# A change to a kernel

A Trainium2 kernel in Tile for eight cores. Each change is traced through the code before it is run; then its result is given, and at the end why.

## The inputs

From the reference program:

~~~python
D_MODEL = 1024
BATCH = 1
SEQ = 512
DEPTH = 1
N_MIXERS = 2
EPS = 1e-6
POOL_WINDOWS = (2, 4, 8, 16)
POOL_GROUPS = 4
POOL_GC = D_MODEL // POOL_GROUPS
MLSTM_HEADS = 8
MLSTM_DV = D_MODEL // MLSTM_HEADS
MLSTM_DQK = MLSTM_DV // 2
QK_W = MLSTM_HEADS * MLSTM_DQK
V_W = MLSTM_HEADS * MLSTM_DV
IN_W = 2 * QK_W + 2 * V_W + 2 * MLSTM_HEADS
CONV_K = 4
CHUNK = 64
N_GROUPS = 4
EXPERTS_PER_GROUP = 4
N_EXPERTS = N_GROUPS * EXPERTS_PER_GROUP
TOP_K = 2
D_FF_EXPERT = D_MODEL // 2
N_POOL = (DEPTH + N_MIXERS - 1) // N_MIXERS
N_MLSTM = DEPTH // N_MIXERS
kernel_name = "hybrid_pool_mlstm_hmoe"
_drawn_inputs = setup_float32
def setup_float32(seed: int = 0) -> dict:
    key = jax.random.key(0)
    ks = jax.random.split(key, 20)
    D = D_MODEL
    f32 = jnp.float32
    nrm = lambda k, shape, s: jax.random.normal(k, shape, f32) * s
    b_f = (jnp.tile(jnp.linspace(3.0, 6.0, MLSTM_HEADS, dtype=f32)[None], (N_MLSTM, 1))
           + nrm(ks[8], (N_MLSTM, MLSTM_HEADS), 0.1))
    return {
        "x": nrm(ks[0], (BATCH, SEQ, D), 1.0),
        "mix_norm": 1.0 + nrm(ks[1], (DEPTH, D), 0.02),
        "pool_w": nrm(ks[2], (N_POOL, POOL_GROUPS, POOL_GC, POOL_GC), POOL_GC ** -0.5),
        "pool_scale": 1.0 + nrm(ks[3], (N_POOL, D), 0.02),
        "w_in": nrm(ks[4], (N_MLSTM, D, IN_W), D ** -0.5),
        "conv_w": nrm(ks[5], (N_MLSTM, CONV_K, 2 * QK_W), CONV_K ** -0.5),
        "conv_b": nrm(ks[6], (N_MLSTM, 2 * QK_W), 0.01),
        "gate_bias_i": nrm(ks[7], (N_MLSTM, MLSTM_HEADS), 0.01),
        "gate_bias_f": b_f,
        "head_norm": 1.0 + nrm(ks[9], (N_MLSTM, V_W), 0.02),
        "w_out": nrm(ks[10], (N_MLSTM, V_W, D), V_W ** -0.5),
        "ffn_norm": 1.0 + nrm(ks[11], (DEPTH, D), 0.02),
        "w_group_router": nrm(ks[12], (DEPTH, D, N_GROUPS), D ** -0.5),
        "b_group_router": nrm(ks[13], (DEPTH, N_GROUPS), 0.01),
        "w_expert_router": nrm(ks[14], (DEPTH, D, N_EXPERTS), D ** -0.5),
        "b_expert_router": nrm(ks[15], (DEPTH, N_EXPERTS), 0.01),
        "w_gate": nrm(ks[16], (DEPTH, N_EXPERTS, D, D_FF_EXPERT), D ** -0.5),
        "w_up": nrm(ks[17], (DEPTH, N_EXPERTS, D, D_FF_EXPERT), D ** -0.5),
        "w_down": nrm(ks[18], (DEPTH, N_EXPERTS, D_FF_EXPERT, D), D_FF_EXPERT ** -0.5),
        "final_norm": 1.0 + nrm(ks[19], (D,), 0.02),
    }
def setup_float32(seed=0):
    import zlib
    import numpy as np
    out = dict(_drawn_inputs(seed))
    spreads = {}
    factors = {'b_group_router': 7.232,
     'b_expert_router': 19.464,
     'final_norm': 8.014,
     'pool_scale': 3.102,
     'ffn_norm': 3.166}
    for name, (base, spread) in spreads.items():
        noise = np.random.default_rng([zlib.crc32(name.encode()), seed]).standard_normal(out[name].shape)
        drawn = base * np.exp(spread * noise) if base else spread * noise
        out[name] = __import__('jax').numpy.asarray(drawn.astype(out[name].dtype))
    for name, factor in factors.items():
        out[name] = (out[name] * factor).astype(out[name].dtype)
    return out
def setup_inputs():
    return {k: jnp.asarray(v).astype(jnp.bfloat16) for k, v in setup_float32(0).items()}
~~~

## The kernel

This version passes the check below.

~~~python
import numpy as np
from concourse import bass, mybir
from concourse.libnrt import PhysicalAddress, logical_to_physical_core_id
from concourse.kernels.custom_comms.operand import get_peer_info
ALL = ("core_a", "core_b", "hbm")
BF = mybir.dt.bfloat16
F32 = mybir.dt.float32
ALU = mybir.AluOpType
ACTF = mybir.ActivationFunctionType
AX = mybir.AxisListType
POOL = mybir.EngineType.Pool
G8 = [list(range(8))]
D = 1024
T = 512
WINDOWS = (2, 4, 8, 16)
E = 96
ROWS = 32
EPS = 1e-6
def input_shard_spec():
    return {}
def _phys(arm, r):
    lg = arm.logical - arm.logical % 8 + r
    p = logical_to_physical_core_id(lg, arm.node_id_4, trn_type="TRN2")
    return PhysicalAddress.from_phys(p % 128, node_id=arm.node_id_4)
def _peer(arm, r):
    return get_peer_info(arm.pa, _phys(arm, r))
def _incs(arm, senders):
    return sum(
        bin(get_peer_info(_phys(arm, r), arm.pa).peer_dma_mask).count("1") for r in senders
    )
def _pool_matrix():
    b = np.zeros((2, 80, 4, 64), np.float32)
    for first in range(2):
        base = 0 if first == 0 else 64
        for gi, w in enumerate(WINDOWS):
            for t in range(64):
                cnt = min(base + t + 1, w)
                for dt in range(w):
                    src = t - dt
                    if src >= 0:
                        b[first, src, gi, t] += 1.0 / cnt
                    elif first == 1:
                        b[first, 80 + src, gi, t] += 1.0 / cnt
                b[first, t, gi, t] -= 1.0
    sel = np.zeros((2, 80, 64), np.float32)
    sel[0, 0:64] = np.eye(64)
    sel[1, 16:80] = np.eye(64)
    b = b.reshape(2, 80, 256)
    b[1] = np.concatenate([b[1, 64:80], b[1, 0:64]], 0)
    return np.concatenate([b, sel], 2).reshape(2 * 80, 320)
def _consts_bf():
    c = np.zeros((128, 608), np.float32)
    c[:, 0:128] = np.triu(np.ones((128, 128)), 1)
    c[:, 128:256] = 1.0
    c[:, 256:352] = np.arange(1, 97)[None, :]
    c[:, 352:608] = (np.arange(2)[:, None, None] * 16 + np.zeros((1, 8, 1)) + np.arange(16)[None, None, :]).reshape(1, 256)
    return c
def kernel(tc, ins, outs):
    import ml_dtypes
    nc = tc.nc
    out = outs[0][0]
    V, A, P, PE = nc.vector, nc.scalar, nc.gpsimd, nc.tensor
    x = ins["x"][0]
    cbf_d = nc.inline_tensor(_consts_bf().astype(ml_dtypes.bfloat16), name="cbf_d")
    id_d = nc.inline_tensor(np.eye(128).astype(ml_dtypes.bfloat16), name="id_d")
    b_d = nc.inline_tensor(_pool_matrix(), name="b_d")
    pid = nc.sync.partition_id()
    with tc.sbuf_pool(name="sb", bufs=1) as sb, tc.psum_pool(name="ps", bufs=1) as ps, tc.manual_schedule():
        def bank(i, shape, dt, name):
            return ps.tile(shape, dt, name=name, tag=f"b{i}")
        epst = sb.tile([128, 1], F32, name="epst")
        wz = sb.tile([128, 512], BF, name="wz")
        xts = sb.tile([128, 8, 128], BF, name="xts")
        dummy = sb.tile([1, 1], F32, name="dummy")
        V.memset(wz[:], 1.0)
        V.memset(epst[:], EPS)
        V.memset(xts[:, :, 80:128], 0.0)
        vpid = nc.vector.partition_id()
        dmb = [None]
        def warm(n, b=7):
            if not n:
                return
            if dmb[0] is None or dmb[0][0] != b:
                dmb[0] = (b, bank(b, [128, 512], F32, f"dmb{b}"))
            for _ in range(n):
                PE.matmul(dmb[0][1][:], lhsT=wz[:, 0:128], rhs=wz[:], start=True, stop=True)
        ident_t = sb.tile([128, 128], BF, name="ident")
        A.dma_start(ident_t[:], id_d[:, :])
        ident = ident_t[:]
        pw = [sb.tile([128, 4, 256], BF, name=f"pw{h}") for h in range(2)]
        def ld_pw(q, h):
            q.dma_start(pw[h][:], ins["pool_w"][0][2 * h:2 * h + 2].rearrange("g (k p) d -> p (g k) d", p=128))
        ld_pw(A, 0)
        A.activation(dummy[:], epst[0:1, :], ACTF.Sqrt)
        vecs = sb.tile([24, 128], BF, name="vecs")
        wrg = sb.tile([8, 128, 4], BF, name="wrg")
        rb = sb.tile([64, 20], BF, name="rb")
        wr = sb.tile([128, 8, 20], BF, name="wr")
        P.dma_start(wrg[:], ins["w_group_router"][0].rearrange("(k p) e -> k p e", p=128))
        P.dma_start(vecs[0:8, :], ins["ffn_norm"][0].rearrange("(k p) -> k p", p=128))
        P.dma_start(vecs[8:16, :], ins["pool_scale"][0].rearrange("(k p) -> k p", p=128))
        P.dma_start(vecs[16:24, :], ins["mix_norm"][0].rearrange("(k p) -> k p", p=128))
        P.dma_start(rb[:, 0:4], ins["b_group_router"][0:1, :].to_broadcast([64, 4]))
        P.dma_start(rb[:, 4:20], ins["b_expert_router"][0:1, :].to_broadcast([64, 16]))
        notfirst = (pid + 7) // 8
        xt = sb.tile([80, D], BF, name="xt")
        nc.sync.dma_start(xt[:], x[bass.ds((pid * 64 + 433 - notfirst * 16) % 433, 80), :])
        nc.sync.dma_start(wr[:, :, 4:20], ins["w_expert_router"][0].rearrange("(k p) e -> p k e", p=128))
        b_sb = sb.tile([80, 320], F32, name="b_sb")
        nc.sync.dma_start(b_sb[:], b_d[bass.ds(notfirst * 80, 80), :])
        ld_pw(nc.sync, 1)
        scb = sb.tile([128, D], BF, name="scb")
        nc.sync.dma_start(scb[:], ins["pool_scale"][0:1, :].to_broadcast([128, D]))
        cbf = sb.tile([128, 608], BF, name="cbf")
        nc.sync.dma_start(cbf[:], cbf_d[:, :])
        ffnb = sb.tile([64, D], BF, name="ffnb")
        nc.sync.dma_start(ffnb[:], ins["ffn_norm"][0:1, :].to_broadcast([64, D]))
        ustrict = cbf[:, 0:128]
        ones = cbf[:, 128:256]
        iotae = cbf[:, 256:352]
        iotas = cbf[:, 352:608]
        wg_d, wu_d, wd_d = ins["w_gate"][0], ins["w_up"][0], ins["w_down"][0]
        wg = [[sb.tile([128, 4, 512], BF, name=f"wg{e}{h}") for h in range(2)] for e in range(2)]
        wu = [[sb.tile([128, 4, 512], BF, name=f"wu{e}{h}") for h in range(2)] for e in range(2)]
        wd = [[sb.tile([128, 4, 512], BF, name=f"wd{e}{h}") for h in range(2)] for e in range(2)]
        e0 = pid * 2
        def ldw(t, src):
            nc.sync.dma_start(t[:], src.rearrange("(k p) f -> p k f", p=128))
        def ldh(t, src, h):
            ldw(t[h], src[h * 512:(h + 1) * 512, :])
        ldh(wg[0], wg_d[bass.ds(e0, 1)][0], 0)
        ldh(wg[0], wg_d[bass.ds(e0, 1)][0], 1)
        ldh(wu[0], wu_d[bass.ds(e0, 1)][0], 0)
        ldh(wu[0], wu_d[bass.ds(e0, 1)][0], 1)
        ldh(wg[1], wg_d[bass.ds(e0 + 1, 1)][0], 0)
        PIECES = ((0, 512), (512, 256), (768, 256))
        QUART = ((0, 0), (0, 256), (1, 0), (2, 0))
        xin = [sb.tile([128, 2, 512], BF, name=f"xin{h}") for h in range(2)]
        msk = sb.tile([128, 2, 16], BF, name="msk")
        win = sb.tile([128, 2, 16], BF, name="win")
        yret = [sb.tile([128, 2, n], BF, name=f"yret{o}") for o, n in PIECES]
        fin = [sb.tile([64, 8, 256], BF, name=f"fin{h}") for h in range(4)]
        def rsq(dst, a, b, c):
            if c is not None:
                V.tensor_scalar(b, b, c, None, op0=ALU.add)
            A.activation(dst, a, ACTF.Sqrt, bias=b)
            V.reciprocal(dst, dst)
        warm(6)
        junk = sb.tile([128, 512], BF, name="junk")
        junk2 = sb.tile([128, 512], BF, name="junk2")
        ssx = sb.tile([80, 2], F32, name="ssx")
        rx = sb.tile([80, 1], F32, name="rx")
        bp = sb.tile([80, 320], BF, name="bp")
        bpf = sb.tile([80, 256], F32, name="bpf")
        A.activation(junk[0:80, :], xt[:, 0:512], ACTF.Square, scale=1 / 32, accum_out=ssx[:, 0:1])
        V.scalar_tensor_tensor(junk2[0:80, :], xt[:, 512:1024], 1 / 1024, xt[:, 512:1024],
                               op0=ALU.mult, op1=ALU.mult, accum_out=ssx[:, 1:2])
        V.tensor_scalar(ssx[:, 1:2], ssx[:, 1:2], EPS, None, op0=ALU.add)
        A.activation(rx[:], ssx[:, 0:1], ACTF.Sqrt, bias=ssx[:, 1:2])
        pwt = [sb.tile([128, 4, 256], BF, name=f"pwt{h}") for h in range(2)]
        pwp = [bank(1 + hh, [128, 4, 256], BF, f"pwp{hh}") for hh in range(2)]
        def tr_pw(hh):
            for gd in range(4):
                g2, dd = gd // 2, gd % 2
                for kk in range(2):
                    PE.transpose(pwp[hh][:, gd, kk * 128:(kk + 1) * 128],
                                 pw[hh][:, g2 * 2 + kk, dd * 128:(dd + 1) * 128], ident)
        w1v = sb.tile([128, 2, 8, 20], F32, name="w1v")
        whl = sb.tile([128, 2, 8, 40], BF, name="whl")
        vc = sb.tile([128, 3, 8], F32, name="vc")
        mixc = vc[:, 2, :]
        tr_pw(0)
        vep = bank(3, [128, 3, 8], BF, "vep")
        wrp = bank(6, [128, 4, 8], BF, "wrp")
        PE.transpose(vep[:].rearrange("p a b -> p (a b)"), vecs[:], ident[0:24, 0:24])
        for e in range(4):
            PE.transpose(wrp[:, e, :], wrg[:, :, e], ident[0:8, 0:8])
        xtp = bank(0, [128, 8, 80], BF, "xtp")
        for k in range(8):
            PE.transpose(xtp[:, k, :], xt[:, k * 128:(k + 1) * 128], ident[0:80, 0:80])
        V.tensor_copy(vc[:], vep[:])
        V.tensor_copy(bp[:, 256:320], b_sb[:, 256:320])
        V.tensor_tensor(vc[:, 1, :], vc[:, 1, :], vc[:, 0, :], op=ALU.mult)
        V.tensor_copy(wr[:, :, 0:4], wrp[:].rearrange("p e k -> p k e"))
        V.reciprocal(rx[:], rx[:])
        A.copy(pwt[0][:], pwp[0][:])
        A.copy(xts[:, :, 0:80], xtp[:])
        hps = [bank(4 + h, [64, 512], F32, f"hps{h}") for h in range(2)]
        ssh = sb.tile([64, 2], F32, name="ssh")
        rh = sb.tile([64, 1], F32, name="rh")
        for h in range(2):
            PE.matmul(hps[h][:], lhsT=bp[:, 256:320], rhs=xt[:, h * 512:(h + 1) * 512], start=True, stop=False)
        tr_pw(1)
        A.copy(pwt[1][:], pwp[1][:])
        V.tensor_tensor(w1v[:, 1], wr[:], vc[:, 1, :].unsqueeze(2).to_broadcast([128, 8, 20]), op=ALU.mult)
        V.tensor_scalar(bp[:, 0:256], b_sb[:, 0:256], rx[:], None, op0=ALU.mult)
        V.tensor_copy(whl[:, 1, :, 0:20], w1v[:, 1])
        V.tensor_tensor(w1v[:, 0], wr[:], vc[:, 0, :].unsqueeze(2).to_broadcast([128, 8, 20]), op=ALU.mult)
        V.tensor_tensor(whl[:, 1, :, 20:40], w1v[:, 1], whl[:, 1, :, 0:20], op=ALU.subtract)
        V.tensor_copy(whl[:, 0, :, 0:20], w1v[:, 0])
        A.activation(bpf[:], b_sb[:, 0:256], ACTF.Copy, scale=rx[:])
        pws = [sb.tile([128, 2, 2, 256], BF, name=f"pws{h}") for h in range(2)]
        scb4 = scb[:].rearrange("p (g d) -> p g d", g=4).unsqueeze(2).to_broadcast([128, 4, 2, 256])
        def mk_pws(eng, h):
            eng.tensor_tensor(pws[h][:], pw[h][:].rearrange("p (g k) d -> p g k d", k=2),
                              scb4[:, 2 * h:2 * h + 2], op=ALU.mult)
        mk_pws(P, 0)
        ptp = bank(3, [128, 8, 64], F32, "ptp")
        for k in range(8):
            PE.matmul(ptp[:, k, :], lhsT=xt[:, k * 128:(k + 1) * 128],
                      rhs=bp[:, (k // 2) * 64:(k // 2 + 1) * 64], start=True, stop=True)
        pts = sb.tile([128, 8, 64], BF, name="pts")
        V.tensor_tensor(pts[:], ptp[:], mixc.unsqueeze(2).to_broadcast([128, 8, 64]), op=ALU.mult)
        mk_pws(V, 1)
        V.tensor_tensor(whl[:, 0, :, 20:40], w1v[:, 0], whl[:, 0, :, 0:20], op=ALU.subtract)
        warm(2)
        def mix(h):
            for g2 in range(2):
                for kk in range(2):
                    PE.matmul(hps[h][:, g2 * 256:(g2 + 1) * 256], lhsT=pts[:, (h * 2 + g2) * 2 + kk, :],
                              rhs=pws[h][:, g2, kk, :], start=False, stop=(g2 == 1 and kk == 1))
            A.activation(junk[0:64, :], hps[h][:], ACTF.Square, scale=1 / 32, accum_out=ssh[:, h:h + 1])
        mps = bank(6, [128, 8, 20], F32, "mps")
        for g in range(4):
            for kk in range(2):
                n = 0
                for dd in range(2):
                    for w in range(2):
                        PE.matmul(mps[:, g * 2 + kk, :],
                                  lhsT=pwt[g // 2][:, (g % 2) * 2 + dd, kk * 128:(kk + 1) * 128],
                                  rhs=whl[:, 1, g * 2 + dd, 20 * w:20 * w + 20], start=(n == 0), stop=(n == 3))
                        n += 1
        mix(1)
        mix(0)
        w2 = sb.tile([128, 8, 20], F32, name="w2")
        w2hl = sb.tile([128, 8, 40], BF, name="w2hl")
        V.tensor_tensor(w2[:], mps[:], mixc.unsqueeze(2).to_broadcast([128, 8, 20]), op=ALU.mult)
        V.tensor_copy(w2hl[:, :, 0:20], w2[:])
        V.tensor_tensor(w2hl[:, :, 20:40], w2[:], w2hl[:, :, 0:20], op=ALU.subtract)
        V.tensor_scalar(ssh[:, 1:2], ssh[:, 1:2], EPS, None, op0=ALU.add)
        ups = bank(0, [128, 4, 20], F32, "ups")
        ups4 = bank(1, [128, 20], F32, "ups4")
        for k in range(8):
            for i in range(2):
                PE.matmul(ups[:, k // 2, :], lhsT=xts[:, k, :], rhs=w2hl[:, k, 20 * i:20 * i + 20],
                          start=(k % 2 == 0 and i == 0), stop=(k % 2 == 1 and i == 1))
        for k in range(8):
            for i in range(2):
                PE.matmul(ups4[:], lhsT=xts[:, k, :], rhs=whl[:, 0, k, 20 * i:20 * i + 20],
                          start=(k == 0 and i == 0), stop=(k == 7 and i == 1))
        us = sb.tile([80, 4, 20], F32, name="us")
        us4 = sb.tile([80, 20], F32, name="us4")
        V.tensor_copy(us[:], ups[0:80])
        V.tensor_copy(us4[:], ups4[0:80])
        lps = bank(2, [64, 20], F32, "lps")
        for g in range(4):
            PE.matmul(lps[:], lhsT=bpf[:, g * 64:(g + 1) * 64], rhs=us[:, g, :], start=(g == 0), stop=False)
        PE.matmul(lps[:], lhsT=b_sb[:, 256:320], rhs=us4[:], start=False, stop=True)
        xn = sb.tile([64, D], BF, name="xn")
        hr = sb.tile([64, D], BF, name="hr")
        lg = sb.tile([64, 20], F32, name="lg")
        rsq(rh[:], ssh[:, 0:1], ssh[:, 1:2], None)
        for h in (1, 0):
            sl = slice(h * 512, h * 512 + 512)
            A.activation(hr[:, sl], hps[h][:], ACTF.Copy, scale=rh[:])
            P.tensor_tensor(xn[:, sl], hr[:, sl], ffnb[:, sl], op=ALU.mult)
        A.activation(dummy[:], epst[0:1, :], ACTF.Exp)
        warm(7)
        V.scalar_tensor_tensor(lg[:], lps[:], rh[:], rb[:], op0=ALU.mult, op1=ALU.add)
        ngm = sb.tile([64, 1], F32, name="ngm")
        V.tensor_reduce(ngm[:], lg[:, 0:4], axis=AX.X, op=ALU.max, negate=True)
        gex = sb.tile([64, 4], F32, name="gex")
        gsum = sb.tile([64, 1], F32, name="gsum")
        A.activation(gex[:], lg[:, 0:4], ACTF.Exp, bias=ngm[:], accum_out=gsum[:])
        gneg = sb.tile([64, 4], F32, name="gneg")
        V.tensor_scalar(gneg[:], lg[:, 0:4], ngm[:], 0.0, op0=ALU.add, op1=ALU.is_lt)
        elm = sb.tile([64, 4, 4], F32, name="elm")
        V.scalar_tensor_tensor(elm[:], gneg[:].unsqueeze(2).to_broadcast([64, 4, 4]), -1e30,
                               lg[:, 4:20].rearrange("p (a b) -> p a b", a=4), op0=ALU.mult, op1=ALU.add)
        elf = elm[:].rearrange("p a b -> p (a b)")
        m8 = sb.tile([64, 8], F32, name="m8")
        pmx = sb.tile([64, 8], F32, name="pmx")
        V.tensor_reduce(pmx[:], elm[:].rearrange("p a (c b) -> p (a c) b", b=2), axis=AX.X, op=ALU.max)
        V.max(m8[:], elf)
        mask8 = sb.tile([64, 8], BF, name="mask8")
        V.tensor_scalar(mask8[:], pmx[:], m8[:, 1:2], None, op0=ALU.is_ge)
        pps = bank(0, [64, 8], F32, "pps")
        c8 = sb.tile([64, 8], BF, name="c8")
        V.tensor_scalar(c8[:], pmx[:], m8[:, 1:2], 64.0, op0=ALU.is_lt, op1=ALU.mult)
        PE.matmul(pps[:], lhsT=ustrict[0:64, 0:64], rhs=mask8[:], start=True, stop=False)
        PE.matmul(pps[:], lhsT=ident[0:64, 0:64], rhs=c8[:], start=False, stop=True)
        warm(0)
        nm1 = sb.tile([64, 1], F32, name="nm1")
        V.tensor_scalar(nm1[:], m8[:, 0:1], -1.0, None, op0=ALU.mult)
        sel16 = sb.tile([64, 16], BF, name="sel16")
        V.tensor_scalar(sel16[:], elf, m8[:, 1:2], None, op0=ALU.is_ge)
        eex = sb.tile([64, 16], F32, name="eex")
        A.activation(eex[:], elf, ACTF.Exp, bias=nm1[:])
        pd = sb.tile([64, 2, 8, 16], BF, name="pd")
        V.tensor_tensor(pd[:], iotas[0:64, :].rearrange("p (j s q) -> p j s q", j=2, s=8),
                        pps[:].unsqueeze(1).unsqueeze(3).to_broadcast([64, 2, 8, 16]), op=ALU.is_equal)
        ovf = sb.tile([128, 8], F32, name="ovf")
        ovo = sb.tile([64, 1], BF, name="ovo")
        V.scalar_tensor_tensor(ovf[0:64, :], pps[:], float(ROWS) - 0.5, mask8[:], op0=ALU.is_ge, op1=ALU.mult)
        V.tensor_reduce(ovo[:], ovf[0:64, :], axis=AX.X, op=ALU.max)
        def pdj(j):
            return pd[:, j].rearrange("p s q -> p (s q)")
        def a2a(cc, dst, src, sem):
            return cc.remote_dma_broadcast_einops(
                dst, src, remote_sem=sem, rearrange="R (S p) j c -> S (R p) j c", sizes={"p": 16})
        hf = sb.tile([64, D], BF, name="hf")
        ovb = sb.tile([128, 1], BF, name="ovb")
        fl1 = sb.tile([1, 4], F32, name="fl1")
        flg = sb.tile([1, 8, 4], F32, name="flg")
        fli = sb.tile([1, 1], mybir.dt.int32, name="fli")
        msnd = sb.tile([128, 2, 16], BF, name="msnd")
        wsnd = sb.tile([128, 2, 16], BF, name="wsnd")
        xsnd = [sb.tile([128, 2, 512], BF, name=f"xsnd{h}") for h in range(2)]
        pret = sb.tile([128, 2, 64], BF, name="pret")
        fnb = sb.tile([64, D], BF, name="fnb")
        mk = sb.tile([128, 2, 2], BF, name="mk")
        pos = sb.tile([128, 2, 2], BF, name="pos")
        pg = sb.tile([128, 2, 2, E], BF, name="pg")
        wmc = sb.tile([128, 2, 2], BF, name="wmc")
        xe = [sb.tile([128, 2, 2, E], BF, name=f"xe{kp}") for kp in range(4)]
        def slots():
            V.tensor_copy(mk[:], msk[:, :, bass.ds(vpid * 2, 2)])
            qps = bank(0, [128, 2, 2], F32, "qps")
            PE.matmul(qps[:, 0, :], lhsT=ustrict, rhs=mk[:, 0, :], start=True, stop=True)
            PE.matmul(qps[:, 1, :], lhsT=ustrict, rhs=mk[:, 1, :], start=True, stop=False)
            PE.matmul(qps[:, 1, :], lhsT=ones, rhs=mk[:, 0, :], start=False, stop=True)
            prp = bank(1, [128, 2, 64], BF, "prp")
            for j in range(2):
                PE.transpose(prp[:, j, :], pdj(j), ident[0:64, 0:64])
            A.copy(pret[:], prp[:])
            warm(5)
            V.scalar_tensor_tensor(pos[:], qps[:], 1.0, mk[:], op0=ALU.add, op1=ALU.mult)
            V.tensor_tensor(pg[:], iotae.unsqueeze(1).unsqueeze(1).to_broadcast([128, 2, 2, E]),
                            pos[:].unsqueeze(3).to_broadcast([128, 2, 2, E]), op=ALU.is_equal)
        def gather(kp):
            xps = bank(2 + kp, [128, 2, 2 * E], F32, f"xps{kp}")
            for k2 in range(2):
                k = kp * 2 + k2
                for j in range(2):
                    PE.matmul(xps[:, k2, :], lhsT=xin[k // 4][:, j, (k % 4) * 128:(k % 4 + 1) * 128],
                              rhs=pg[:, j].rearrange("p e s -> p (e s)"), start=(j == 0), stop=(j == 1))
            (A.copy if kp % 2 == 0 else V.tensor_copy)(
                xe[kp][:].rearrange("p k e s -> p k (e s)"), xps[:])
        with tc.collective(replica_groups=G8, shared_outs=[msk[:], win[:], xin[0][:], xin[1][:], flg[:]], sems=5,
                           stream="disp") as cc:
            sps = [[bank((1, 2, 3, 6)[h * 2 + j], [128, 512], F32, f"sps{h}{j}") for j in range(2)] for h in range(2)]
            def rows(src, name):
                t = bank(0, [128, 2, 16], F32, name)
                for j in range(2):
                    PE.matmul(t[:, j, :], lhsT=pdj(j), rhs=src, start=True, stop=True)
                return t
            def disp(h):
                for j in range(2):
                    PE.matmul(sps[h][j][:], lhsT=pdj(j), rhs=xn[:, h * 512:(h + 1) * 512], start=True, stop=True)
            mps_ = rows(sel16[:], "mrow")
            disp(1)
            A.copy(msnd[:], mps_[:])
            im = a2a(cc, msk[:], msnd[:], cc.sems[0])
            disp(0)
            warm(5)
            A.copy(xsnd[1][:, 0, :], sps[1][0][:])
            V.tensor_copy(xsnd[1][:, 1, :], sps[1][1][:])
            i2 = a2a(cc, xin[1][:], xsnd[1][:], cc.sems[2])
            A.copy(xsnd[0][:, 0, :], sps[0][0][:])
            V.tensor_copy(xsnd[0][:, 1, :], sps[0][1][:])
            i1 = a2a(cc, xin[0][:], xsnd[0][:], cc.sems[1])
            e2 = sb.tile([64, 16], F32, name="e2")
            esum = sb.tile([64, 1], F32, name="esum")
            V.scalar_tensor_tensor(e2[:], elf, m8[:, 1:2], eex[:], op0=ALU.is_ge, op1=ALU.mult, accum_out=esum[:])
            rden = sb.tile([64, 1], F32, name="rden")
            V.tensor_tensor(rden[:], esum[:], gsum[:], op=ALU.mult)
            V.reciprocal(rden[:], rden[:])
            comb = sb.tile([64, 16], BF, name="comb")
            V.tensor_scalar(comb[:], e2[:], rden[:], None, op0=ALU.mult)
            wps = rows(comb[:], "wrow")
            A.copy(wsnd[:], wps[:])
            i0 = a2a(cc, win[:], wsnd[:], cc.sems[3])
            V.tensor_copy(wg[1][1][0:1, 0, 0:1], xsnd[0][0:1, 1, 0:1])
            ldh(wg[1], wg_d[bass.ds(e0 + 1, 1)][0], 1)
            ldh(wu[1], wu_d[bass.ds(e0 + 1, 1)][0], 0)
            ldh(wu[1], wu_d[bass.ds(e0 + 1, 1)][0], 1)
            for e, h in ((0, 0), (0, 1), (1, 0), (1, 1)):
                ldw(wd[e][h], wd_d[bass.ds(e0 + e, 1)][0][:, h * 512:(h + 1) * 512])
            nc.sync.dma_start(fnb[:], ins["final_norm"][:].unsqueeze(0).to_broadcast([64, D]))
            for h in range(2):
                A.copy(hf[:, h * 512:(h + 1) * 512], hps[h][:])
            cc.wait_inc(cc.sems[0], im, acquire=[msk[:]])
            cc.wait_inc(cc.sems[2], i2, acquire=[xin[1][:]])
            cc.wait_inc(cc.sems[1], i1, acquire=[xin[0][:]])
            cc.wait_inc(cc.sems[3], i0, acquire=[win[:]])
            slots()
            for kp in (2, 3):
                gather(kp)
            V.tensor_reduce(ovf[:, 0:1], pos[:].rearrange("p a b -> p (a b)"), axis=AX.X, op=ALU.max)
            V.tensor_scalar(ovb[:], ovf[:, 0:1], float(E), None, op0=ALU.is_gt)
            flp = bank(1, [1, 1], F32, "flp")
            PE.matmul(flp[:], lhsT=ovb[:], rhs=ones[:, 0:1], start=True, stop=False)
            PE.matmul(flp[:], lhsT=ovo[:], rhs=ones[0:64, 0:1], start=False, stop=True)
            for kp in (0, 1):
                gather(kp)
            V.memset(fl1[:], 0.0)
            V.tensor_copy(fl1[:, 0:1], flp[:])
            fi = cc.remote_dma_broadcast_einops(flg[:], fl1[:], remote_sem=cc.sems[4], repeat="R p f -> S p R f")
            cc.wait_inc(cc.sems[4], fi, acquire=[flg[:]])
        for h in range(4):
            P.memset(fin[h][:], 0.0)
        cps = bank(0, [E, 2, 2, 128], BF, "cps")
        for e in range(2):
            for j in range(2):
                PE.transpose(cps[:, e, j, :], pg[:, j, e, :], ident)
        cmb = sb.tile([E, 2, 2, 128], BF, name="cmb")
        A.copy(cmb[:], cps[:])
        act = [[sb.tile([128, 2, E], BF, name=f"act{e}{fp}") for fp in range(2)] for e in range(2)]
        th = sb.tile([128, 2, 4, E], F32, name="th")
        t1 = sb.tile([128, 2, 4, E], F32, name="t1")
        for e in range(2):
            for fp in range(2):
                bb = ((6, 7), (2, 3))[fp] if e == 0 else ((0, 1), (6, 7))[fp]
                hg = bank(bb[0], [128, 2, E], F32, f"hg{e}{fp}")
                hu = bank(bb[1], [128, 2, E], F32, f"hu{e}{fp}")
                for dst, w in ((hg, wg[e]), (hu, wu[e])):
                    for f2 in range(2):
                        ft = fp * 2 + f2
                        for k in (4, 5, 6, 7, 0, 1, 2, 3):
                            PE.matmul(dst[:, f2, :], lhsT=w[k // 4][:, k % 4, ft * 128:(ft + 1) * 128],
                                      rhs=xe[k // 2][:, k % 2, e, :], start=(k == 4), stop=(k == 3))
                if e == 1 and fp == 0:
                    V.tensor_reduce(ovf[0:1, 0:1], flg[:].rearrange("p a b -> p (a b)"), axis=AX.X, op=ALU.max)
                    V.tensor_copy(fli[:], ovf[0:1, 0:1])
                if e == 0 and fp == 0:
                    V.tensor_copy(wmc[:], win[:, :, bass.ds(vpid * 2, 2)])
                    wcp = bank(4, [E, 2], F32, "wcp")
                    for e_ in range(2):
                        for j in range(2):
                            PE.matmul(wcp[:, e_:e_ + 1], lhsT=pg[:, j, e_, :], rhs=wmc[:, j, e_:e_ + 1], start=(j == 0), stop=(j == 1))
                    wcol = sb.tile([E, 2], F32, name="wcol")
                    V.tensor_scalar(wcol[:], wcp[:], 0.5, None, op0=ALU.mult)
                fs = slice(fp * 2, fp * 2 + 2)
                A.activation(th[:, e, fs], hg[:], ACTF.Tanh, scale=0.5)
                V.scalar_tensor_tensor(t1[:, e, fs], th[:, e, fs], 1.0, hg[:], op0=ALU.add, op1=ALU.mult)
                V.tensor_tensor(act[e][fp][:], t1[:, e, fs], hu[:], op=ALU.mult)
        A.activation(dummy[:], epst[0:1, :], ACTF.Sqrt)
        def fallback():
            rv_ = nc.values_load(fli[0:1, 0:1], min_val=0, max_val=1024)
            with tc.If(rv_ > 0):
                xnt = sb.tile([128, 8, 64], BF, name="xnt")
                fg = sb.tile([128, 8, 512], BF, name="fg")
                fu = sb.tile([128, 8, 512], BF, name="fu")
                fd = sb.tile([128, 4, D], BF, name="fd")
                fth = sb.tile([128, 256], F32, name="fth")
                fact = sb.tile([128, 4, 64], BF, name="fact")
                fcb = sb.tile([64, 16], F32, name="fcb")
                yacc = sb.tile([64, D], F32, name="yacc")
                xnp = bank(2, [128, 8, 64], BF, "xnp")
                for k in range(8):
                    PE.transpose(xnp[:, k, :], xn[:, k * 128:(k + 1) * 128], ident[0:64, 0:64])
                V.tensor_copy(xnt[:], xnp[:])
                V.tensor_scalar(fcb[:], comb[:], 0.5, None, op0=ALU.mult)
                V.memset(yacc[:], 0.0)
                with tc.For_i(0, 16, 1) as ei:
                    nc.sync.dma_start(fg[:], wg_d[bass.ds(ei, 1)][0].rearrange("(k p) f -> p k f", p=128))
                    nc.sync.dma_start(fu[:], wu_d[bass.ds(ei, 1)][0].rearrange("(k p) f -> p k f", p=128))
                    nc.sync.dma_start(fd[:], wd_d[bass.ds(ei, 1)][0].rearrange("(k p) f -> p k f", p=128))
                    fgp = bank(4, [128, 4, 64], F32, "fgp")
                    fup = bank(5, [128, 4, 64], F32, "fup")
                    for dst, w in ((fgp, fg), (fup, fu)):
                        for ft in range(4):
                            for k in range(8):
                                PE.matmul(dst[:, ft, :], lhsT=w[:, k, ft * 128:(ft + 1) * 128], rhs=xnt[:, k, :],
                                          start=(k == 0), stop=(k == 7))
                    A.activation(fth[:], fgp[:].rearrange("p a b -> p (a b)"), ACTF.Tanh, scale=0.5)
                    V.scalar_tensor_tensor(fth[:], fth[:], 1.0, fgp[:].rearrange("p a b -> p (a b)"),
                                           op0=ALU.add, op1=ALU.mult)
                    V.tensor_tensor(fact[:].rearrange("p a b -> p (a b)"), fth[:],
                                    fup[:].rearrange("p a b -> p (a b)"), op=ALU.mult)
                    for h in range(2):
                        fyp = bank(6 + h, [64, 512], F32, f"fyp{h}")
                        for q in range(4):
                            PE.matmul(fyp[:], lhsT=fact[:, q, :], rhs=fd[:, q, h * 512:(h + 1) * 512],
                                      start=(q == 0), stop=(q == 3))
                        V.scalar_tensor_tensor(yacc[:, h * 512:(h + 1) * 512], fyp[:], fcb[:, bass.ds(ei, 1)],
                                               yacc[:, h * 512:(h + 1) * 512], op0=ALU.mult, op1=ALU.add)
                V.tensor_tensor(hf[:], hf[:], yacc[:], op=ALU.add)
                V.memset(pret[:], 0.0)
                A.activation(dummy[:], epst[0:1, :], ACTF.Sqrt)
        ye = [[sb.tile([E, n], BF, name=f"ye{e}{o}") for o, n in PIECES] for e in range(2)]
        ysnd = [sb.tile([128, 2, n], BF, name=f"ysnd{o}") for o, n in PIECES]
        vpp = [None] * 4
        with tc.collective(replica_groups=G8, shared_outs=[t[:] for t in yret], sems=3, stream="ret") as cc:
            ysp = [None] * 3
            def down(e, o, n, b):
                yep = bank(b, [E, n], F32, f"yep{e}{o}")
                for q in range(4):
                    PE.matmul(yep[:], lhsT=act[e][q // 2][:, q % 2, :], rhs=wd[e][o // 512][:, q, o % 512:o % 512 + n],
                              start=(q == 0), stop=(q == 3))
                return yep
            def ev(eng, dst, src, e):
                if eng is A:
                    A.activation(dst, src, ACTF.Copy, scale=wcol[:, e:e + 1])
                else:
                    V.tensor_scalar(dst, src, wcol[:, e:e + 1], None, op0=ALU.mult)
            def comb_rows(e, i, js=(0, 1)):
                for j in js:
                    PE.matmul(ysp[i][j][:], lhsT=cmb[:, e, j, :], rhs=ye[e][i][:], start=(e == 0), stop=(e == 1))
            def send(i):
                V.tensor_copy(ysnd[i][:, 0, :], ysp[i][0][:])
                A.copy(ysnd[i][:, 1, :], ysp[i][1][:])
                return a2a(cc, yret[i][:], ysnd[i][:], cc.sems[i])
            def mk(i, j, b):
                return bank(b, [128, PIECES[i][1]], F32, f"ysp{i}{j}")
            ya = down(0, 0, 512, 4)
            ev(A, ye[0][0][:], ya[:], 0)
            yb = down(0, 512, 512, 5)
            ev(V, ye[0][1][:], yb[:, 0:256], 0)
            ev(V, ye[0][2][:], yb[:, 256:512], 0)
            ysp[0] = [mk(0, 0, 0), mk(0, 1, 1)]
            ysp[1] = [mk(1, 0, 2), mk(1, 1, 3)]
            ya = down(1, 0, 512, 6)
            ev(A, ye[1][0][:], ya[:], 1)
            comb_rows(0, 0)
            comb_rows(0, 1)
            comb_rows(1, 0)
            i0 = send(0)
            yb = down(1, 512, 256, 4)
            ev(V, ye[1][1][:], yb[:], 1)
            ysp[2] = [mk(2, 0, 7), None]
            comb_rows(0, 2, (0,))
            yc = down(1, 768, 256, 5)
            ysp[2][1] = mk(2, 1, 6)
            comb_rows(1, 1)
            ev(A, ye[1][2][:], yc[:], 1)
            comb_rows(0, 2, (1,))
            comb_rows(1, 2)
            i1 = send(1)
            i2 = send(2)
            fallback()
            for q in range(4):
                vpp[q] = bank((0, 1, 5, 3)[q], [64, 256], F32, f"vp{q}")
                PE.matmul(vpp[q][:], lhsT=ident[0:64, 0:64], rhs=hf[:, q * 256:(q + 1) * 256], start=True, stop=False)
            warm(0, b=4)
            cc.wait_inc(cc.sems[0], i0, acquire=[yret[0][:]])
            cc.wait_inc(cc.sems[1], i1, acquire=[yret[1][:]])
            cc.wait_inc(cc.sems[2], i2, acquire=[yret[2][:]])
        ssv = sb.tile([64, 4], F32, name="ssv")
        rv = sb.tile([64, 1], F32, name="rv")
        rva = sb.tile([64, 1], F32, name="rva")
        vf = [sb.tile([64, 256], BF, name=f"vf{q}") for q in range(4)]
        vs = sb.tile([64, 256], F32, name="vs")
        for q, (i, o) in enumerate(QUART):
            for j in range(2):
                PE.matmul(vpp[q][:], lhsT=pret[:, j, :], rhs=yret[i][:, j, o:o + 256], start=False, stop=(j == 1))
        def sq(q):
            A.activation(junk[0:64, 0:256], vpp[q][:], ACTF.Square, scale=1 / 32, accum_out=ssv[:, q:q + 1])
        def vmul(q):
            V.tensor_tensor(vf[q][:], vpp[q][:], fnb[:, q * 256:(q + 1) * 256], op=ALU.mult)
        sq(0)
        V.tensor_copy(vs[:], vpp[1][:])
        V.scalar_tensor_tensor(junk2[0:64, 0:256], vs[:], 1 / 1024, vs[:], op0=ALU.mult, op1=ALU.mult,
                               accum_out=ssv[:, 1:2])
        P.tensor_tensor(vf[1][:], vs[:], fnb[:, 256:512], op=ALU.mult)
        V.tensor_scalar(rva[:], ssv[:, 0:1], ssv[:, 1:2], EPS, op0=ALU.add, op1=ALU.add)
        sq(2)
        V.tensor_tensor(rva[:], rva[:], ssv[:, 2:3], op=ALU.add)
        sq(3)
        A.activation(rv[:], ssv[:, 3:4], ACTF.Sqrt, bias=rva[:])
        vmul(0)
        V.reciprocal(rv[:], rv[:])
        with tc.collective(replica_groups=G8, shared_outs=[f[:] for f in fin], sems=4, stream="fin") as cc:
            def move(hs, first):
                for arm in tc.SwitchCoreId([POOL], n=128):
                    r = arm.logical % 8
                    if r:
                        pr = _peer(arm, 0)
                        for h in hs:
                            cc.remote_dma(fin[h][:, r, :], fin[h][:, 0, :], remote_sem=cc.sems[h], pid=pr.peer_pid,
                                          routing_id=pr.peer_routing_id, dma_engine_mask=pr.peer_dma_mask)
                    else:
                        if first:
                            cc.wait_entry_barrier(synchronizes=[f[:] for f in fin])
                        for h in hs:
                            cc.wait_inc(cc.sems[h], _incs(arm, range(1, 8)), acquire=[fin[h][:]])
            A.activation(fin[1][:, 0, :], vf[1][:], ACTF.Copy, scale=rv[:])
            V.tensor_scalar(fin[0][:, 0, :], vf[0][:], rv[:], None, op0=ALU.mult)
            for q in (2, 3):
                V.scalar_tensor_tensor(fin[q][:, 0, :], vpp[q][:], rv[:], fnb[:, q * 256:(q + 1) * 256],
                                       op0=ALU.mult, op1=ALU.mult)
            move((0, 1, 2, 3), True)
        for h in range(4):
            nc.sync.dma_start(out[:, h * 256:(h + 1) * 256].rearrange("(r p) c -> p r c", r=8), fin[h][:])
~~~

## The check

Each version is built for the chip and then run in the instruction-level simulator with its race detector on. The run must end, and the outputs must be finite and agree with the reference within bounds. A version can fail by a data race, a semaphore race, a deadlock, NaN or inf, wrong values, a read of memory that it has not written, or a refusal by the build. The simulator fills memory that was never written with NaN and refuses most reads of bytes that still belong to an earlier tile. Tile gives a tile its slot at its first write; tiles of one tag take their slots in the order in which the code first writes them, while other ready work may be reordered; a deadlock over slots is found when the kernel is built.

## Change 1, to the kernel above

~~~diff
--- before.py
+++ after.py
@@ -323,20 +323,6 @@
         pg = sb.tile([128, 2, 2, E], BF, name="pg")
         wmc = sb.tile([128, 2, 2], BF, name="wmc")
         xe = [sb.tile([128, 2, 2, E], BF, name=f"xe{kp}") for kp in range(4)]
-        def slots():
-            V.tensor_copy(mk[:], msk[:, :, bass.ds(vpid * 2, 2)])
-            qps = bank(0, [128, 2, 2], F32, "qps")
-            PE.matmul(qps[:, 0, :], lhsT=ustrict, rhs=mk[:, 0, :], start=True, stop=True)
-            PE.matmul(qps[:, 1, :], lhsT=ustrict, rhs=mk[:, 1, :], start=True, stop=False)
-            PE.matmul(qps[:, 1, :], lhsT=ones, rhs=mk[:, 0, :], start=False, stop=True)
-            prp = bank(1, [128, 2, 64], BF, "prp")
-            for j in range(2):
-                PE.transpose(prp[:, j, :], pdj(j), ident[0:64, 0:64])
-            A.copy(pret[:], prp[:])
-            warm(5)
-            V.scalar_tensor_tensor(pos[:], qps[:], 1.0, mk[:], op0=ALU.add, op1=ALU.mult)
-            V.tensor_tensor(pg[:], iotae.unsqueeze(1).unsqueeze(1).to_broadcast([128, 2, 2, E]),
-                            pos[:].unsqueeze(3).to_broadcast([128, 2, 2, E]), op=ALU.is_equal)
         def gather(kp):
             xps = bank(2 + kp, [128, 2, 2 * E], F32, f"xps{kp}")
             for k2 in range(2):
@@ -346,7 +332,7 @@
                               rhs=pg[:, j].rearrange("p e s -> p (e s)"), start=(j == 0), stop=(j == 1))
             (A.copy if kp % 2 == 0 else V.tensor_copy)(
                 xe[kp][:].rearrange("p k e s -> p k (e s)"), xps[:])
-        with tc.collective(replica_groups=G8, shared_outs=[msk[:], win[:], xin[0][:], xin[1][:], flg[:]], sems=5,
+        with tc.collective(replica_groups=G8, shared_outs=[msk[:], win[:], xin[0][:], xin[1][:]], sems=4,
                            stream="disp") as cc:
             sps = [[bank((1, 2, 3, 6)[h * 2 + j], [128, 512], F32, f"sps{h}{j}") for j in range(2)] for h in range(2)]
             def rows(src, name):
@@ -362,24 +348,16 @@
             A.copy(msnd[:], mps_[:])
             im = a2a(cc, msk[:], msnd[:], cc.sems[0])
             disp(0)
-            warm(5)
+            prp = bank(7, [128, 2, 64], BF, "prp")
+            for j in range(2):
+                PE.transpose(prp[:, j, :], pdj(j), ident[0:64, 0:64])
+            warm(3)
             A.copy(xsnd[1][:, 0, :], sps[1][0][:])
             V.tensor_copy(xsnd[1][:, 1, :], sps[1][1][:])
             i2 = a2a(cc, xin[1][:], xsnd[1][:], cc.sems[2])
             A.copy(xsnd[0][:, 0, :], sps[0][0][:])
             V.tensor_copy(xsnd[0][:, 1, :], sps[0][1][:])
             i1 = a2a(cc, xin[0][:], xsnd[0][:], cc.sems[1])
-            e2 = sb.tile([64, 16], F32, name="e2")
-            esum = sb.tile([64, 1], F32, name="esum")
-            V.scalar_tensor_tensor(e2[:], elf, m8[:, 1:2], eex[:], op0=ALU.is_ge, op1=ALU.mult, accum_out=esum[:])
-            rden = sb.tile([64, 1], F32, name="rden")
-            V.tensor_tensor(rden[:], esum[:], gsum[:], op=ALU.mult)
-            V.reciprocal(rden[:], rden[:])
-            comb = sb.tile([64, 16], BF, name="comb")
-            V.tensor_scalar(comb[:], e2[:], rden[:], None, op0=ALU.mult)
-            wps = rows(comb[:], "wrow")
-            A.copy(wsnd[:], wps[:])
-            i0 = a2a(cc, win[:], wsnd[:], cc.sems[3])
             V.tensor_copy(wg[1][1][0:1, 0, 0:1], xsnd[0][0:1, 1, 0:1])
             ldh(wg[1], wg_d[bass.ds(e0 + 1, 1)][0], 1)
             ldh(wu[1], wu_d[bass.ds(e0 + 1, 1)][0], 0)
@@ -387,29 +365,38 @@
             for e, h in ((0, 0), (0, 1), (1, 0), (1, 1)):
                 ldw(wd[e][h], wd_d[bass.ds(e0 + e, 1)][0][:, h * 512:(h + 1) * 512])
             nc.sync.dma_start(fnb[:], ins["final_norm"][:].unsqueeze(0).to_broadcast([64, D]))
+            e2 = sb.tile([64, 16], F32, name="e2")
+            esum = sb.tile([64, 1], F32, name="esum")
+            V.scalar_tensor_tensor(e2[:], elf, m8[:, 1:2], eex[:], op0=ALU.is_ge, op1=ALU.mult, accum_out=esum[:])
+            rden = sb.tile([64, 1], F32, name="rden")
+            V.tensor_tensor(rden[:], esum[:], gsum[:], op=ALU.mult)
+            V.reciprocal(rden[:], rden[:])
+            cc.wait_inc(cc.sems[0], im, acquire=[msk[:]])
+            V.tensor_copy(mk[:], msk[:, :, bass.ds(vpid * 2, 2)])
+            comb = sb.tile([64, 16], BF, name="comb")
+            V.tensor_scalar(comb[:], e2[:], rden[:], None, op0=ALU.mult)
+            qps = bank(1, [128, 2, 2], F32, "qps")
+            PE.matmul(qps[:, 0, :], lhsT=ustrict, rhs=mk[:, 0, :], start=True, stop=True)
+            PE.matmul(qps[:, 1, :], lhsT=ustrict, rhs=mk[:, 1, :], start=True, stop=False)
+            PE.matmul(qps[:, 1, :], lhsT=ones, rhs=mk[:, 0, :], start=False, stop=True)
+            wps = rows(comb[:], "wrow")
+            V.scalar_tensor_tensor(pos[:], qps[:], 1.0, mk[:], op0=ALU.add, op1=ALU.mult)
+            V.tensor_tensor(pg[:], iotae.unsqueeze(1).unsqueeze(1).to_broadcast([128, 2, 2, E]),
+                            pos[:].unsqueeze(3).to_broadcast([128, 2, 2, E]), op=ALU.is_equal)
+            A.copy(wsnd[:], wps[:])
+            i0 = a2a(cc, win[:], wsnd[:], cc.sems[3])
+            A.copy(pret[:], prp[:])
             for h in range(2):
                 A.copy(hf[:, h * 512:(h + 1) * 512], hps[h][:])
-            cc.wait_inc(cc.sems[0], im, acquire=[msk[:]])
+            warm(3, b=0)
             cc.wait_inc(cc.sems[2], i2, acquire=[xin[1][:]])
             cc.wait_inc(cc.sems[1], i1, acquire=[xin[0][:]])
             cc.wait_inc(cc.sems[3], i0, acquire=[win[:]])
-            slots()
-            for kp in (2, 3):
-                gather(kp)
-            V.tensor_reduce(ovf[:, 0:1], pos[:].rearrange("p a b -> p (a b)"), axis=AX.X, op=ALU.max)
-            V.tensor_scalar(ovb[:], ovf[:, 0:1], float(E), None, op0=ALU.is_gt)
-            flp = bank(1, [1, 1], F32, "flp")
-            PE.matmul(flp[:], lhsT=ovb[:], rhs=ones[:, 0:1], start=True, stop=False)
-            PE.matmul(flp[:], lhsT=ovo[:], rhs=ones[0:64, 0:1], start=False, stop=True)
-            for kp in (0, 1):
-                gather(kp)
-            V.memset(fl1[:], 0.0)
-            V.tensor_copy(fl1[:, 0:1], flp[:])
-            fi = cc.remote_dma_broadcast_einops(flg[:], fl1[:], remote_sem=cc.sems[4], repeat="R p f -> S p R f")
-            cc.wait_inc(cc.sems[4], fi, acquire=[flg[:]])
         for h in range(4):
             P.memset(fin[h][:], 0.0)
-        cps = bank(0, [E, 2, 2, 128], BF, "cps")
+        for kp in (2, 3, 0, 1):
+            gather(kp)
+        cps = bank(1, [E, 2, 2, 128], BF, "cps")
         for e in range(2):
             for j in range(2):
                 PE.transpose(cps[:, e, j, :], pg[:, j, e, :], ident)
@@ -418,33 +405,6 @@
         act = [[sb.tile([128, 2, E], BF, name=f"act{e}{fp}") for fp in range(2)] for e in range(2)]
         th = sb.tile([128, 2, 4, E], F32, name="th")
         t1 = sb.tile([128, 2, 4, E], F32, name="t1")
-        for e in range(2):
-            for fp in range(2):
-                bb = ((6, 7), (2, 3))[fp] if e == 0 else ((0, 1), (6, 7))[fp]
-                hg = bank(bb[0], [128, 2, E], F32, f"hg{e}{fp}")
-                hu = bank(bb[1], [128, 2, E], F32, f"hu{e}{fp}")
-                for dst, w in ((hg, wg[e]), (hu, wu[e])):
-                    for f2 in range(2):
-                        ft = fp * 2 + f2
-                        for k in (4, 5, 6, 7, 0, 1, 2, 3):
-                            PE.matmul(dst[:, f2, :], lhsT=w[k // 4][:, k % 4, ft * 128:(ft + 1) * 128],
-                                      rhs=xe[k // 2][:, k % 2, e, :], start=(k == 4), stop=(k == 3))
-                if e == 1 and fp == 0:
-                    V.tensor_reduce(ovf[0:1, 0:1], flg[:].rearrange("p a b -> p (a b)"), axis=AX.X, op=ALU.max)
-                    V.tensor_copy(fli[:], ovf[0:1, 0:1])
-                if e == 0 and fp == 0:
-                    V.tensor_copy(wmc[:], win[:, :, bass.ds(vpid * 2, 2)])
-                    wcp = bank(4, [E, 2], F32, "wcp")
-                    for e_ in range(2):
-                        for j in range(2):
-                            PE.matmul(wcp[:, e_:e_ + 1], lhsT=pg[:, j, e_, :], rhs=wmc[:, j, e_:e_ + 1], start=(j == 0), stop=(j == 1))
-                    wcol = sb.tile([E, 2], F32, name="wcol")
-                    V.tensor_scalar(wcol[:], wcp[:], 0.5, None, op0=ALU.mult)
-                fs = slice(fp * 2, fp * 2 + 2)
-                A.activation(th[:, e, fs], hg[:], ACTF.Tanh, scale=0.5)
-                V.scalar_tensor_tensor(t1[:, e, fs], th[:, e, fs], 1.0, hg[:], op0=ALU.add, op1=ALU.mult)
-                V.tensor_tensor(act[e][fp][:], t1[:, e, fs], hu[:], op=ALU.mult)
-        A.activation(dummy[:], epst[0:1, :], ACTF.Sqrt)
         def fallback():
             rv_ = nc.values_load(fli[0:1, 0:1], min_val=0, max_val=1024)
             with tc.If(rv_ > 0):
@@ -491,7 +451,41 @@
         ye = [[sb.tile([E, n], BF, name=f"ye{e}{o}") for o, n in PIECES] for e in range(2)]
         ysnd = [sb.tile([128, 2, n], BF, name=f"ysnd{o}") for o, n in PIECES]
         vpp = [None] * 4
-        with tc.collective(replica_groups=G8, shared_outs=[t[:] for t in yret], sems=3, stream="ret") as cc:
+        with tc.collective(replica_groups=G8, shared_outs=[t[:] for t in yret] + [flg[:]], sems=4, stream="ret") as cc:
+            for e in range(2):
+                for fp in range(2):
+                    bb = ((6, 7), (2, 3))[fp] if e == 0 else ((0, 1), (6, 7))[fp]
+                    hg = bank(bb[0], [128, 2, E], F32, f"hg{e}{fp}")
+                    hu = bank(bb[1], [128, 2, E], F32, f"hu{e}{fp}")
+                    for dst, w in ((hg, wg[e]), (hu, wu[e])):
+                        for f2 in range(2):
+                            ft = fp * 2 + f2
+                            for k in (4, 5, 6, 7, 0, 1, 2, 3):
+                                PE.matmul(dst[:, f2, :], lhsT=w[k // 4][:, k % 4, ft * 128:(ft + 1) * 128],
+                                          rhs=xe[k // 2][:, k % 2, e, :], start=(k == 4), stop=(k == 3))
+                    if e == 0 and fp == 0:
+                        V.tensor_copy(wmc[:], win[:, :, bass.ds(vpid * 2, 2)])
+                        wcp = bank(4, [E, 2], F32, "wcp")
+                        for e_ in range(2):
+                            for j in range(2):
+                                PE.matmul(wcp[:, e_:e_ + 1], lhsT=pg[:, j, e_, :], rhs=wmc[:, j, e_:e_ + 1], start=(j == 0), stop=(j == 1))
+                        wcol = sb.tile([E, 2], F32, name="wcol")
+                        V.tensor_scalar(wcol[:], wcp[:], 0.5, None, op0=ALU.mult)
+                        V.tensor_reduce(ovf[:, 0:1], pos[:].rearrange("p a b -> p (a b)"), axis=AX.X, op=ALU.max)
+                        V.tensor_scalar(ovb[:], ovf[:, 0:1], float(E), None, op0=ALU.is_gt)
+                    if e == 0 and fp == 1:
+                        flp = bank(5, [1, 1], F32, "flp")
+                        PE.matmul(flp[:], lhsT=ovb[:], rhs=ones[:, 0:1], start=True, stop=False)
+                        PE.matmul(flp[:], lhsT=ovo[:], rhs=ones[0:64, 0:1], start=False, stop=True)
+                        V.memset(fl1[:], 0.0)
+                        V.tensor_copy(fl1[:, 0:1], flp[:])
+                        fi = cc.remote_dma_broadcast_einops(flg[:], fl1[:], remote_sem=cc.sems[3], repeat="R p f -> S p R f")
+                        cc.wait_inc(cc.sems[3], fi, acquire=[flg[:]])
+                    fs = slice(fp * 2, fp * 2 + 2)
+                    A.activation(th[:, e, fs], hg[:], ACTF.Tanh, scale=0.5)
+                    V.scalar_tensor_tensor(t1[:, e, fs], th[:, e, fs], 1.0, hg[:], op0=ALU.add, op1=ALU.mult)
+                    V.tensor_tensor(act[e][fp][:], t1[:, e, fs], hu[:], op=ALU.mult)
+            A.activation(dummy[:], epst[0:1, :], ACTF.Sqrt)
             ysp = [None] * 3
             def down(e, o, n, b):
                 yep = bank(b, [E, n], F32, f"yep{e}{o}")
@@ -525,6 +519,8 @@
             comb_rows(0, 0)
             comb_rows(0, 1)
             comb_rows(1, 0)
+            V.tensor_reduce(ovf[0:1, 0:1], flg[:].rearrange("p a b -> p (a b)"), axis=AX.X, op=ALU.max)
+            V.tensor_copy(fli[:], ovf[0:1, 0:1])
             i0 = send(0)
             yb = down(1, 512, 256, 4)
             ev(V, ye[1][1][:], yb[:], 1)
@@ -550,25 +546,30 @@
         rv = sb.tile([64, 1], F32, name="rv")
         rva = sb.tile([64, 1], F32, name="rva")
         vf = [sb.tile([64, 256], BF, name=f"vf{q}") for q in range(4)]
-        vs = sb.tile([64, 256], F32, name="vs")
+        vs = sb.tile([64, 256], BF, name="vs")
+        bst = sb.tile([64, 6], F32, name="bst")
+        bag = sb.tile([64, 2], F32, name="bag")
         for q, (i, o) in enumerate(QUART):
             for j in range(2):
                 PE.matmul(vpp[q][:], lhsT=pret[:, j, :], rhs=yret[i][:, j, o:o + 256], start=False, stop=(j == 1))
         def sq(q):
             A.activation(junk[0:64, 0:256], vpp[q][:], ACTF.Square, scale=1 / 32, accum_out=ssv[:, q:q + 1])
-        def vmul(q):
-            V.tensor_tensor(vf[q][:], vpp[q][:], fnb[:, q * 256:(q + 1) * 256], op=ALU.mult)
+        def vmul(q, eng):
+            eng.tensor_tensor(vf[q][:], vpp[q][:], fnb[:, q * 256:(q + 1) * 256], op=ALU.mult)
         sq(0)
-        V.tensor_copy(vs[:], vpp[1][:])
-        V.scalar_tensor_tensor(junk2[0:64, 0:256], vs[:], 1 / 1024, vs[:], op0=ALU.mult, op1=ALU.mult,
-                               accum_out=ssv[:, 1:2])
+        vmul(0, V)
+        A.copy(vs[:], vpp[1][:])
+        V.bn_stats(bst[:], vpp[1][:])
+        V.bn_aggr(bag[:], bst[:])
         P.tensor_tensor(vf[1][:], vs[:], fnb[:, 256:512], op=ALU.mult)
-        V.tensor_scalar(rva[:], ssv[:, 0:1], ssv[:, 1:2], EPS, op0=ALU.add, op1=ALU.add)
         sq(2)
-        V.tensor_tensor(rva[:], rva[:], ssv[:, 2:3], op=ALU.add)
+        V.scalar_tensor_tensor(rva[:], bag[:, 0:1], bag[:, 0:1], bag[:, 1:2], op0=ALU.mult, op1=ALU.add)
+        V.tensor_scalar(rva[:], rva[:], 0.25, ssv[:, 0:1], op0=ALU.mult, op1=ALU.add)
+        V.tensor_scalar(rva[:], rva[:], ssv[:, 2:3], EPS, op0=ALU.add, op1=ALU.add)
         sq(3)
         A.activation(rv[:], ssv[:, 3:4], ACTF.Sqrt, bias=rva[:])
-        vmul(0)
+        vmul(2, V)
+        vmul(3, V)
         V.reciprocal(rv[:], rv[:])
         with tc.collective(replica_groups=G8, shared_outs=[f[:] for f in fin], sems=4, stream="fin") as cc:
             def move(hs, first):
@@ -584,11 +585,10 @@
                             cc.wait_entry_barrier(synchronizes=[f[:] for f in fin])
                         for h in hs:
                             cc.wait_inc(cc.sems[h], _incs(arm, range(1, 8)), acquire=[fin[h][:]])
-            A.activation(fin[1][:, 0, :], vf[1][:], ACTF.Copy, scale=rv[:])
-            V.tensor_scalar(fin[0][:, 0, :], vf[0][:], rv[:], None, op0=ALU.mult)
-            for q in (2, 3):
-                V.scalar_tensor_tensor(fin[q][:, 0, :], vpp[q][:], rv[:], fnb[:, q * 256:(q + 1) * 256],
-                                       op0=ALU.mult, op1=ALU.mult)
+            for q in (1, 3):
+                A.activation(fin[q][:, 0, :], vf[q][:], ACTF.Copy, scale=rv[:])
+            for q in (0, 2):
+                V.tensor_scalar(fin[q][:, 0, :], vf[q][:], rv[:], None, op0=ALU.mult)
             move((0, 1, 2, 3), True)
         for h in range(4):
             nc.sync.dma_start(out[:, h * 256:(h + 1) * 256].rearrange("(r p) c -> p r c", r=8), fin[h][:])
~~~

### Trace

1. The hunks in order.
- `slots()` goes; its body is spread inline.
- Collective "disp" drops `flg` and takes `sems=4`.
- After `disp(0)`, `prp` moves to bank 7, and `warm(5)` becomes `warm(3)`.
- The `e2`/`comb`/`wps` block moves below the weight loads. The `msk` wait, `mk`, `qps` (bank 1), `pos` and `pg` now precede the `win` send. `warm(3, b=0)` is new.
- Gathers run after the collective; `cps` moves from bank 0 to 1.
- The expert loop and flag exchange move into "ret", now `sems=4` with `flg` shared; `flp` takes bank 5.
- The `flg` reduce into `fli` moves before `send(0)`.
- The tail uses `bn_stats`/`bn_aggr`, a BF `vs`, `vmul(q, eng)`, and rearranged `fin` writes.

2. Semaphores of "disp". `msk` uses `cc.sems[0]`, `xin[0]` `sems[1]`, `xin[1]` `sems[2]`, `win` `sems[3]`: four indices under `sems=4`. Each has one send and one wait. The `win` send now follows `cc.wait_inc(cc.sems[0], im, ...)`. Could cores wait on one another? The `msk` sends read only `msnd` from `mps_`, traced before any `wait_inc`, so no core's `msk` send waits for another's. No cycle.

3. Semaphores of "ret". `send(0..2)` use `sems[0..2]`, the flag `sems[3]`. The flag send needs `flp`, from `ovb` and `ovo`. `ovb` comes from `pos` at e=0, fp=0, and `flp` is written at e=0, fp=1. No peer's flag depends on the local reduce that waits for `flg`. `fli` is written before `fallback()` reads it, after the acquire. This closes on `cc.wait_inc(cc.sems[3], fi, acquire=[flg[:]])`.

4. Moved names. `mk` is written by `V.tensor_copy(mk[:], msk...)` after the `msk` acquire and before `qps`. `comb` exists before `rows(comb[:], "wrow")` and before the fallback. `pret` is written from `prp` before the final matmuls. `wmc` reads `win` after its acquire. Each read has its writer above it.

5. Bank 0, from `pps` to `hg10`: `pps`, `mrow`, `wrow`, `dmb0`, `hg10`. `pps` is last read by `pd` and `ovf`, before `rows`. `mrow` is read by `A.copy(msnd...)` and `wrow` by `A.copy(wsnd...)`. `warm(3, b=0)` changes the bank number, so `dmb[0][0] != b` holds (7 against 0) and a fresh tile is made. Its last access is the third matmul; `hg10` comes later. In order.

6. Bank 1, from `sps00` to `ysp01`: `sps00`, `qps`, `cps`, `hu10`, `ysp01`. `sps00` is read by `A.copy(xsnd[0][:, 0, :]...)` before `qps` is written; `qps` is read by `pos` before `cps`; `A.copy(cmb...)` reads `cps`. In order.

7. Banks 2 to 5. `xps0` and `xps1` follow `sps01` and `sps10`, both copied to `xsnd`. `xps2` and `xps3` follow `hps0` and `hps1`, last read by the `hf` copies. `wcp` follows `xps2` in bank 4, and `flp` follows `xps3` in bank 5. `flp` is read by the `fl1` copy before `down(0, 512, 512, 5)`. These chains run forward.

8. Bank 7. The first `warm(6)` sets `dmb[0] = (7, dmb7)` and writes `dmb7`. `warm(2)` and `warm(7)` reuse it; `warm(0)` returns at once. Then:
`prp = bank(7, [128, 2, 64], BF, "prp")`
two `PE.transpose(prp[:, j, :], ...)`
`warm(3)`.
Does `warm(3)` make a new tile? The test is `dmb[0] is None or dmb[0][0] != b`. `dmb[0][0]` is 7 and `b` defaults to 7, so it is false. The three matmuls write the old `dmb7`, after `prp` has been written in code order.

9. Slots for that pair. Tag `b7` has `bufs=1`, so `prp` needs the only slot, held by `dmb7`. A tile's release depends on all its accessors, so `dmb7` is free only after the `warm(3)` matmuls. Those sit behind the `prp` transposes on PE. In traced order the first transpose waits for the release of `dmb7`, the release waits for `warm(3)`, and `warm(3)` waits its turn behind the transpose: a cycle on one engine.

10. Could reordering break the cycle? The `warm(3)` matmuls read only `wz` and write a tile that already owns its slot, so they are ready before the transposes; a scheduler free to hoist them would release bank 7. But the whole body is under `tc.manual_schedule()`, whose name suggests that traced order stands. Its body is not printed, so this escape stays possible. In the earlier text no later tile of bank 7 was written before the last `warm` on it: the next, `hu00`, came after the `warm(5)` in `slots()`. The new pair lacks that order.

11. Does hardware order help otherwise? The Trainium skill says matmuls start and complete in program order, which would let the writes overwrite one another, not exchange slots. If `warm(3)` were allowed to write bank 7 after `prp`, the zeroed-bit overwrite would also spoil `prp` before `A.copy(pret[:], prp[:])`. Hoisting `warm(3)` leaves `prp` correct.

12. The tail arithmetic. `bn_stats` reads 256 values into six fields, and `bn_aggr` gives mean and variance. `mean*mean + var` is the mean square over 256; times 0.25 it is the sum over 1024, matching `scale=1 / 32` squared in `sq`. Adding `ssv[:, 0:1]`, `ssv[:, 2:3]`, EPS and the `ssv[:, 3:4]` input gives the full sum. The value is right.

13. Tail operands. `vmul` on V has one PSUM input and one SBUF input, within the PSUM limit that the Trainium skill's "PSUM — Partial Sum Buffer" page gives for VectorE. P reads `vs` and `fnb` from SBUF only. A and V both read `vpp[1]`; the same page calls concurrent reads of one bank a collision, but Tile serializes same-bank pairs of two engines within a tensor. `vf[2]` and `vf[3]` are written by `vmul` before the `fin` writes, and the extra bf16 rounding is small.

14. Weighing. Semaphores, moved reads, the other banks and the tail hold up. The one fault is `warm(3)` reusing `dmb7` after `prp` takes its turn on the single slot of `b7`. If PE keeps traced order, the build finds the cycle before any simulation; if ready work is hoisted, the version should pass. The forecast is a slot deadlock at build, with a real chance that hoisting rescues it.

Verdict before the run: it deadlocks (chance of passing: 40 in 100).

### Result

The version deadlocked.

~~~text
concourse.bass_interp.DeadlockException: Deadlock detected!
Tile prp_442 (needed by I-443, InstMatmult from kernel.py::353) is waiting for a slot of tag 'b7' of pool 'ps' (bufs=1); all of that tag's slots are held by dmb7_169.
If the tiles on a line above must be live at the same time, raise bufs= for their tag or give some of them another tag.
Core 0, ins I-444, InstMatmult from kernel.py::353 deadlocked waiting for instruction I-443, InstMatmult from kernel.py::353 to start in instruction I-444
Core 0, ins I-445, InstMatmult from kernel.py::86 deadlocked waiting for instruction I-444, InstMatmult from kernel.py::353 to start in instruction I-445
Core 0, ins I-446, InstMatmult from kernel.py::86 deadlocked waiting for instruction I-445, InstMatmult from kernel.py::86 to start in instruction I-446
Core 0, ins I-447, InstMatmult from kernel.py::86 deadlocked waiting for instruction I-446, InstMatmult from kernel.py::86 to start in instruction I-447
Core 0, ins I-474, InstMatmult from kernel.py::379 deadlocked waiting for instruction I-447, InstMatmult from kernel.py::86 to start in instruction I-474
Core 0, ins I-475, InstMatmult from kernel.py::380 deadlocked waiting for instruction I-474, InstMatmult from kernel.py::379 to start in instruction I-475
Core 0, ins I-476, InstMatmult from kernel.py::381 deadlocked waiting for instruction I-475, InstMatmult from kernel.py::380 to start in instruction I-476
Core 0, ins I-476, InstMatmult from kernel.py::381 deadlocked waiting for instruction I-474, InstMatmult from kernel.py::379 to start in instruction I-476
Core 0, ins I-478, InstMatmult from kernel.py::341 deadlocked waiting for instruction I-476, InstMatmult from kernel.py::381 to start in instruction I-478
Core 0, ins I-479, InstMatmult from kernel.py::341 deadlocked waiting for instruction I-478, InstMatmult from kernels/tile_own_c9784f4
~~~

## Trying a fix

Step 9 found this: `prp_442` (first transpose I-443) needs the `b7` slot held by `dmb7_169`; I-445 to I-447 are `warm(3)`, queued behind I-443 and I-444. Repair: put `warm(3)` before `prp`; a new warm tile instead would wait for `pret`'s copy.

~~~diff
--- before.py
+++ after.py
@@ -349,8 +349,8 @@
             im = a2a(cc, msk[:], msnd[:], cc.sems[0])
             disp(0)
+            warm(3)
             prp = bank(7, [128, 2, 64], BF, "prp")
             for j in range(2):
                 PE.transpose(prp[:, j, :], pdj(j), ident[0:64, 0:64])
-            warm(3)
             A.copy(xsnd[1][:, 0, :], sps[1][0][:])
             V.tensor_copy(xsnd[1][:, 1, :], sps[1][1][:])
~~~

The last `dmb7` matmul now precedes `prp`, so the slot is released by work ahead on PE. `warm(3, b=0)` makes a separate tile in bank 0, and `hu00` takes bank 7 only after `A.copy(pret[:], prp[:])`. No count or space total changes. The rest of the change has not run yet: the flag exchange in "ret" and the `bn_stats` tail could still hide a fault, though their order and arithmetic hold on recounting. Chance of passing: 86 in 100.

The patched version passed the check.

The run confirms that `prp` can take the `b7` slot once `warm(3)` precedes it; it was not made on a chip. The patch cures the fault for the check by reordering PE work and adds no wait. The change keeps its parts; it gives up having the three filler matmuls between the transposes and the `qps` matmuls, which need `mk`. No other printed place needs mending. The flag exchange and `bn_stats` tail passed only together with the rest.

## Why change 1 failed

By Tile's slot handling, a `bufs=1` slot passes on only after the last access of its holder, and `warm` makes a new tile only when `dmb[0]` is `None` or `dmb[0][0] != b`. Under `tc.manual_schedule()` the traced PE order stood in this run, so the first transpose into `prp` waited for matmuls queued behind it. Before the change `prp` sat in bank 1, and `hu00` took bank 7 only after the last `warm`.

On a chip. The build stops while the instructions are being ordered, so no program exists and nothing reaches a chip.

The trace in hindsight. The forecast was right. Steps 8 and 9 decided it, and both hold. Step 10 rested on the unprinted body of `tc.manual_schedule()`; the result settles its doubt, since the three `warm` matmuls were not hoisted above the transposes. Step 14's estimate carried the same doubt. No run shows the overwrite of `prp` that step 11 describes; the order that it calls correct, `warm(3)` first, is the one that the patch writes. The clearances of the semaphores, banks 0 to 5 and the tail are consistent with the patched version passing, as its patch moves `warm(3)` alone and leaves `prp` in bank 7 and `warm(3, b=0)` in place. Step 14 clears the other banks although no step lists the tiles of bank 6.

To carry over. When a new tile is put on a `bufs=1` bank tag that a cached helper tile occupies, check whether the helper writes its old tile again after the new tile's first write; if so, place the helper's last use before that first write, or give one of the two tiles another tag.
